# A change to a kernel

A Trainium2 kernel in Tile for eight cores. Each change is traced through the code before it is run; then its result is given, and at the end why.

## The inputs

From the reference program:

~~~python
D_MODEL = 1024
BATCH = 1
SEQ = 2048
DEPTH = 1
HEAD_DIM = 64
A_Q_HEADS = 8
A_KV_HEADS = 2
A_WINDOW = 128
B_GROUPS = ((128, 1), (512, 4), (2048, 16))
B_HEADS_PER_GROUP = 8
A_WIDTH = A_Q_HEADS * HEAD_DIM
B_WIDTH = B_HEADS_PER_GROUP * HEAD_DIM
N_BRANCHES = 2
N_BUCKETS = 32
MAX_DISTANCE = 1024
REL_HEADS = A_Q_HEADS + len(B_GROUPS) * B_HEADS_PER_GROUP
PROJ_SIZES = (A_WIDTH, A_KV_HEADS * HEAD_DIM, A_KV_HEADS * HEAD_DIM,
              len(B_GROUPS) * B_WIDTH, len(B_GROUPS) * B_WIDTH, len(B_GROUPS) * B_WIDTH,
              A_WIDTH, B_WIDTH, N_BRANCHES * D_MODEL)
IN_WIDTH = sum(PROJ_SIZES)
EPS = 1e-6
NEG_INF = -1e30
kernel_name = "hybrid_gated_window_dilated_attention_block"
_drawn_inputs = setup_float32
def setup_float32(seed: int = 0) -> dict:
    key = jax.random.key(0)
    ks = jax.random.split(key, 16)
    f32 = jnp.float32
    x = jax.random.normal(ks[0], (BATCH, SEQ, D_MODEL), f32)
    norm_gain = 1.0 + 0.02 * jax.random.normal(ks[1], (DEPTH, D_MODEL), f32)
    w_in = jax.random.normal(ks[2], (DEPTH, D_MODEL, IN_WIDTH), f32) * D_MODEL ** -0.5
    q_norm_a = 1.0 + 0.02 * jax.random.normal(ks[3], (DEPTH, HEAD_DIM), f32)
    k_norm_a = 1.0 + 0.02 * jax.random.normal(ks[4], (DEPTH, HEAD_DIM), f32)
    q_norm_b = 1.0 + 0.02 * jax.random.normal(ks[5], (DEPTH, HEAD_DIM), f32)
    k_norm_b = 1.0 + 0.02 * jax.random.normal(ks[6], (DEPTH, HEAD_DIM), f32)
    sink_a = 0.5 * jax.random.normal(ks[7], (DEPTH, A_Q_HEADS), f32)
    rel_bias = 0.5 * jax.random.normal(ks[8], (N_BUCKETS, REL_HEADS), f32)
    w_branch_a = jax.random.normal(ks[9], (DEPTH, A_WIDTH, D_MODEL), f32) * A_WIDTH ** -0.5
    w_branch_b = jax.random.normal(ks[10], (DEPTH, B_WIDTH, D_MODEL), f32) * B_WIDTH ** -0.5
    b_merge = 0.1 * jax.random.normal(ks[11], (DEPTH, N_BRANCHES, D_MODEL), f32)
    w_out = jax.random.normal(ks[12], (DEPTH, D_MODEL, D_MODEL), f32) * D_MODEL ** -0.5
    return {"x": x, "norm_gain": norm_gain, "w_in": w_in, "q_norm_a": q_norm_a,
            "k_norm_a": k_norm_a, "q_norm_b": q_norm_b, "k_norm_b": k_norm_b,
            "sink_a": sink_a, "rel_bias": rel_bias, "w_branch_a": w_branch_a,
            "w_branch_b": w_branch_b, "b_merge": b_merge, "w_out": w_out}
def setup_float32(seed=0):
    import zlib
    import numpy as np
    out = dict(_drawn_inputs(seed))
    spreads = {}
    factors = {'norm_gain': 8.0,
     'q_norm_a': 8.0,
     'k_norm_a': 8.0,
     'q_norm_b': 8.0,
     'k_norm_b': 8.0,
     'sink_a': 8.0,
     'rel_bias': 3.027,
     'b_merge': 8.0}
    for name, (base, spread) in spreads.items():
        noise = np.random.default_rng([zlib.crc32(name.encode()), seed]).standard_normal(out[name].shape)
        drawn = base * np.exp(spread * noise) if base else spread * noise
        out[name] = jnp.asarray(drawn.astype(out[name].dtype))
    for name, factor in factors.items():
        out[name] = (out[name] * factor).astype(out[name].dtype)
    return out
def setup_inputs():
    return {k: jnp.asarray(v).astype(jnp.bfloat16) for k, v in setup_float32(0).items()}
~~~

## The kernel

This version passes the check below.

~~~python
import math
import ml_dtypes
import numpy as np
import concourse.bass as bass
from concourse import mybir
from concourse.dve_ops import TENSOR_TENSOR_REDUCE_ADD_MIN
from concourse.kernels.custom_comms.mesh import tile_mesh_alltoall_device
from concourse.libnrt import PhysicalAddress, get_dma_mask_from_physical
from concourse.masks import make_identity
from concourse.replica_groups import logical_to_physical_core_id
F32 = mybir.dt.float32
BF = mybir.dt.bfloat16
FH = mybir.dt.float16
AF = mybir.ActivationFunctionType
OP = mybir.AluOpType
AX = mybir.AxisListType
PSUM = bass.MemoryType.PSUM
DRAM = bass.MemoryType.DRAM
S = 2048
D = 1024
NT = 16
KD = 8
EPS = 1e-6
NEG = -1e30
ALL = [list(range(8))]
DIL = (1, 1, 4, 16)
HALF = (128, 64, 64, 64)
def input_shard_spec():
    return {"sink_a": (None, ("core_a", "core_b", "hbm"))}
def _bucket(rel):
    half = 16
    me = 8
    n = np.abs(rel)
    nf = np.maximum(n, me).astype(np.float32)
    large = me + (
        np.log(nf / np.float32(me)).astype(np.float32)
        / np.float32(math.log(1024 / me))
        * np.float32(half - me)
    ).astype(np.int32)
    large = np.minimum(large, half - 1)
    return (rel > 0).astype(np.int32) * half + np.where(n < me, n, large)
def _onehots():
    oh = np.zeros((33, 4, 512), np.float32)
    j = np.arange(512)
    rel = j - 255
    for g in range(4):
        ok = np.abs(rel) <= HALF[g]
        b = _bucket(rel * DIL[g])
        oh[b[ok], g, j[ok]] = 1.0
        oh[32, g, j[~ok]] = 1.0
    return oh.astype(ml_dtypes.bfloat16)
def kernel(tc, ins, outs):
    nc = tc.nc
    x = ins["x"]
    out = outs[0]
    w_in = ins["w_in"]
    pid = nc.sync.partition_id()
    PE = nc.tensor
    oh_dram = nc.inline_tensor(_onehots(), name="bucket_onehot")
    from contextlib import ExitStack
    with ExitStack() as st:
        cst = st.enter_context(tc.tile_pool(name="cst", bufs=1))
        dram = st.enter_context(tc.tile_pool(name="dram", bufs=1, space=DRAM))
        wk = st.enter_context(tc.tile_pool(name="wk", bufs=2))
        pp = st.enter_context(tc.tile_pool(name="pp", bufs=2, space=PSUM))
        xo = cst.tile([128, 2, D], BF, name="xo")
        po = nc.sync.snap(pid + 0)
        for c in range(4):
            h = c % 2
            nc.sync.dma_start(
                xo[64 * h : 64 * h + 64, c // 2, :],
                x[0, c * 512 : (c + 1) * 512, :].rearrange("(s i) d -> i s d", i=64)[:, bass.ds(po, 1), :].rearrange(
                    "i s d -> i (s d)"))
        rows = cst.tile([32, 128], BF, name="rows")
        nc.vector.memset(rows[:], 0.0)
        nc.sync.dma_start(rows[0:8, :], ins["norm_gain"][0, :].rearrange("(k p) -> k p", p=128))
        wraw = cst.tile([128, KD, 896], BF, name="wraw", tag="w16a")
        kv = (pid >> 2) * 64
        hd = pid * 64
        def load_w(slot, base, o, n):
            o = nc.sync.snap(o)
            for g in range(n):
                nc.sync.dma_start(
                    wraw[:, :, (slot + g) * 64 : (slot + g + 1) * 64],
                    w_in[0, :, base + 512 * g : base + 512 * g + 512][:, bass.ds(o, 64)].rearrange(
                        "(k p) c -> p k c", p=128),
                )
        load_w(0, 0, hd, 1)
        load_w(1, 768, hd, 3)
        load_w(4, 512, kv, 1)
        load_w(5, 2304, hd, 3)
        load_w(8, 640, kv, 1)
        load_w(9, 3840, hd, 3)
        load_w(12, 5376, hd, 2)
        rbh = cst.tile([33, 4], BF, name="rbh")
        nc.vector.memset(rbh[:], NEG)
        nc.sync.dma_start(
            rbh[0:32, :], ins["rel_bias"][:, :].rearrange("b (g h) -> b g h", h=8)[:, :, bass.ds(po, 1)].rearrange(
                "b g h -> b (g h)"))
        oh = cst.tile([33, 4, 512], BF, name="oh", tag="yRA")
        nc.sync.dma_start(oh[:], oh_dram[:, :, :])
        rows2 = cst.tile([32, 128], BF, name="rows2")
        nc.vector.memset(rows2[:], 0.0)
        nc.sync.dma_start(rows2[8:24, :], ins["b_merge"][0].rearrange("g d -> (g d)").rearrange("(k p) -> k p", p=128))
        for col, nm in enumerate(("q_norm_a", "q_norm_b", "k_norm_a", "k_norm_b")):
            nc.sync.dma_start(
                rows2[24 + col : 25 + col, :].rearrange("p (h c) -> p h c", h=2),
                ins[nm][0:1, :].unsqueeze(1).to_broadcast([1, 2, 64]))
        sink_b = cst.tile([128, 1], BF, name="sink_b")
        nc.sync.dma_start(sink_b[:], ins["sink_a"][0:1, 0:1].to_broadcast([128, 1]))
        idf = cst.tile([128, 128], F32, name="idf")
        make_identity(nc, idf[:])
        idb = cst.tile([128, 128], BF, name="idb")
        nc.vector.tensor_copy(idb[:], idf[:])
        idh = cst.tile([128, 128], FH, name="idh")
        nc.vector.tensor_copy(idh[:], idf[:])
        idp = cst.tile([128, 128], BF, name="idp")
        nc.vector.tensor_copy(
            idp[:].rearrange("p (s c i) -> p s c i", s=8, c=4), idf[:].rearrange("p (c s i) -> p s c i", s=8, c=4))
        mhalf = cst.tile([128, 8], F32, name="mhalf")
        nc.gpsimd.memset(mhalf[:], -0.5)
        warm = cst.tile([128, 1], F32, name="warm")
        nc.scalar.activation(warm[:], idf[:, 0:1], AF.Tanh)
        gps = pp.tile([128, 32], BF, name="gps", tag="acc", bufs=1)
        PE.transpose(gps[:], rows[:], idb[0:32, 0:32])
        gain = cst.tile([128, KD], F32, name="gain")
        nc.vector.tensor_copy(gain[:], gps[:, 0:8])
        so = cst.tile([128, 2], F32, name="so")
        ro = cst.tile([128, 2], F32, name="ro")
        hTo = cst.tile([128, 4, 64, KD], FH, name="hTo")
        hT = cst.tile([128, 4, 8, 64 * KD], FH, name="hT", tag="big")
        for j in range(2):
            junk = wk.tile([128, D], BF, name="junk", tag="ptS")
            nc.scalar.activation(junk[:], xo[:, j, :], AF.Square, accum_out=so[:, j : j + 1])
            nc.gpsimd.tensor_scalar(so[:, j : j + 1], so[:, j : j + 1], 1.0 / D, EPS, op0=OP.mult, op1=OP.add)
            nc.gpsimd.tensor_tensor(ro[:, j : j + 1], so[:, j : j + 1], mhalf[:, 0:1], op=OP.pow)
            xh = wk.tile([128, D], FH, name="xh", tag="ptS")
            nc.vector.tensor_scalar_mul(xh[:], xo[:, j, :], ro[:, j : j + 1])
            ps = pp.tile([128, KD, 128], FH, name="xop", tag="tr")
            for k in range(KD):
                PE.transpose(ps[:, k, :], xh[:, k * 128 : (k + 1) * 128], idh[:])
            for h in range(2):
                nc.vector.tensor_tensor(
                    hTo[:, 2 * j + h, :, :].rearrange("p i k -> p k i"), ps[:, :, 64 * h : 64 * h + 64],
                    gain[:].unsqueeze(2).to_broadcast([128, KD, 64]), op=OP.mult)
        with tc.collective(replica_groups=ALL, shared_outs=[hT[:]], sems=4) as cc:
            for c in range(4):
                inc = cc.remote_dma_broadcast_einops(
                    hT[:, c], hTo[:, c].rearrange("p i k -> p (i k)"), remote_sem=cc.sems[c], repeat="R p f -> S p R f")
                cc.wait_inc(cc.sems[c], inc, acquire=[hT[:, c]])
        hTv = hT[:].rearrange("p c r (i k) -> p (c r i) k", k=KD)
        hTov = hTo[:].rearrange("p c i k -> p (c i) k")
        bps = pp.tile([128, 32], BF, name="bps", tag="acc", bufs=1)
        PE.transpose(bps[:], rows2[:], idb[0:32, 0:32])
        cols = cst.tile([128, 32], F32, name="cols")
        nc.vector.tensor_copy(cols[:], bps[:])
        bm = cst.tile([128, 16], F32, name="bm")
        nc.vector.tensor_scalar_mul(bm[:], cols[:, 8:24], 0.5)
        hg = cst.tile([128, 2], F32, name="hg")
        nc.vector.scalar_tensor_tensor(hg[:], cols[:, 24:26], 0.125, cols[:, 26:28], op0=OP.mult, op1=OP.mult)
        sink = cst.tile([128, 1], F32, name="sink")
        nc.vector.tensor_copy(sink[:], sink_b[:])
        kT = cst.tile([128, 2, S], FH, name="kT", tag="kT")
        qz = [cst.tile([128, S], FH, name=f"qz{g}") for g in range(4)]
        for g in range(4):
            lo = 64 if g in (0, 2) else 0
            nc.gpsimd.memset(qz[g][lo : lo + 64, :], 0.0)
        va = cst.tile([128, NT, 66], BF, name="va")
        vs1 = cst.tile([128, 17, 66], BF, name="vs1")
        vs4 = cst.tile([128, 4, 5, 66], BF, name="vs4")
        vs16 = cst.tile([128, 16, 66], BF, name="vs16")
        nc.gpsimd.memset(va[:, :, 64:65], 1.0)
        nc.gpsimd.memset(vs1[:, :, 64:65], 1.0)
        nc.gpsimd.memset(vs4[:, :, :, 64:65], 1.0)
        nc.gpsimd.memset(vs16[:, :, 64:65], 1.0)
        vd = dram.tile([2, S, 64], BF, name="vd")
        sgT = cst.tile([128, 8, 256], BF, name="sgT")
        nd = [cst.tile([128, NT, 66], F32, name=f"nd{g}") for g in range(4)]
        ndd = dram.tile([2, S, 66], F32, name="ndd")
        bias = [None] * 4
        def make_bias(g):
            bsk = dram.tile([128 * 512 + 512], BF, name=f"bsk{g}")
            lhs = wk.tile([33, 128], BF, name="rbrep")
            nc.vector.tensor_copy(lhs[:], rbh[:, g : g + 1].to_broadcast([33, 128]))
            pl = pp.tile([128, 512], F32, name="pl", tag="sc")
            PE.matmul(pl[:], lhs[:], oh[:, g, :], start=True, stop=True)
            lrep = wk.tile([128, 512], BF, name="lrep", tag="sq")
            nc.vector.tensor_copy(lrep[:], pl[:])
            nc.sync.dma_start(bsk[0 : 128 * 512].rearrange("(p j) -> p j", p=128), lrep[:])
            n = 384 if g == 0 else 256
            bt = cst.tile([128, n], BF, name=f"bias{g}")
            c0 = 255 - (128 if g == 0 else 64)
            src = bsk[c0 : c0 + 128 * 511].rearrange("(p j) -> p j", j=511)[:, 0:n]
            nc.sync.dma_start(bt[:], src)
            bias[g] = bt
        qns = {}
        sgs = {}
        def proj_tile(t):
            pq = pp.tile([128, 512], F32, name="pq", tag="pq")
            pv = pp.tile([128, 384], F32, name="pv", tag="pv", bufs=1)
            for k in range(KD):
                lh = hTv[:, t * 128 : (t + 1) * 128, k]
                PE.matmul(pq[:], lh, wraw[:, k, 0:512], start=(k == 0), stop=(k == KD - 1))
                PE.matmul(pv[:], lh, wraw[:, k, 512:896], start=(k == 0), stop=(k == KD - 1))
            vz = wk.tile([128, 6, 64], BF, name="vz", bufs=3)
            nc.scalar.activation(vz[:], pv[:].rearrange("p (h c) -> p h c", c=64), AF.Copy)
            th = wk.tile([128, 2, 64], F32, name="th")
            nc.scalar.activation(th[:], pv[:, 256:384].rearrange("p (h c) -> p h c", c=64), AF.Tanh, scale=0.5)
            sq = wk.tile([128, 512], F32, name="sq")
            nc.scalar.activation(sq[:], pq[:], AF.Square)
            s8 = wk.tile([128, 8], F32, name="s8")
            nc.vector.tensor_reduce(s8[:], sq[:].rearrange("p (h c) -> p h c", c=64), axis=AX.X, op=OP.add)
            nc.gpsimd.tensor_scalar(s8[:], s8[:], 1.0 / 64, EPS, op0=OP.mult, op1=OP.add)
            r8 = wk.tile([128, 8], F32, name="r8")
            nc.gpsimd.tensor_tensor(r8[:], s8[:], mhalf[:, 0:8], op=OP.pow)
            qn = wk.tile([128, 512], FH, name="qn", bufs=4)
            nc.vector.tensor_tensor(
                qn[:].rearrange("p (h c) -> p h c", c=64), pq[:].rearrange("p (h c) -> p h c", c=64),
                r8[:].unsqueeze(2).to_broadcast([128, 8, 64]), op=OP.mult)
            qns[t] = qn
            sg = wk.tile([128, 2, 64], BF, name="sg", bufs=4)
            nc.vector.scalar_tensor_tensor(sg[:], th[:], 1.0, vz[:, 4:6, :], op0=OP.add, op1=OP.mult)
            sgs[t] = sg
            nc.gpsimd.tensor_copy(va[:, t, 0:64], vz[:, 0, :])
            nc.gpsimd.tensor_copy(vs1[(64 if t else 0) : (128 if t else 64), t, 0:64], vz[0:64, 1, :])
            nc.gpsimd.tensor_copy(vs1[0:64, t + 1, 0:64], vz[64:128, 1, :])
            nc.sync.dma_start(
                vd[:, t * 128 : (t + 1) * 128, :].rearrange("g p d -> p g d"), vz[:, 2:4, :])
            if t % 4 == 1:
                c = t // 4
                if c == 0:
                    nc.sync.dma_start(vs4[0:64, :, 0, 0:64], vd[0, 0:256, :].rearrange("(p r) d -> p r d", r=4))
                else:
                    s4 = 512 * c - 256
                    nc.sync.dma_start(
                        vs4[:, :, c, 0:64], vd[0, s4 : s4 + 512, :].rearrange("(p r) d -> p r d", r=4))
            if t == NT - 1:
                nc.sync.dma_start(vs4[0:64, :, 4, 0:64], vd[0, S - 256 : S, :].rearrange("(p r) d -> p r d", r=4))
                nc.sync.dma_start(vs16[:, :, 0:64], vd[1, :, :].rearrange("(p r) d -> p r d", r=16))
        def qk_pair(i):
            cs = slice(i * 256, (i + 1) * 256)
            ps = pp.tile([128, 4, 256], FH, name="qkp", tag="tr")
            for b in range(4):
                for j in range(2):
                    PE.transpose(ps[:, b, j * 128 : (j + 1) * 128], qns[2 * i + j][:, b * 128 : (b + 1) * 128], idh[:])
            nc.vector.tensor_copy(kT[:, :, cs], ps[:, 2:4, :])
            nc.scalar.activation(qz[0][0:64, cs], ps[0:64, 0, :], AF.Copy, scale=hg[0:64, 0:1])
            nc.vector.tensor_scalar_mul(qz[1][64:128, cs], ps[64:128, 0, :], hg[64:128, 1:2])
            nc.scalar.activation(qz[2][0:64, cs], ps[0:64, 1, :], AF.Copy, scale=hg[0:64, 1:2])
            nc.vector.tensor_scalar_mul(qz[3][64:128, cs], ps[64:128, 1, :], hg[64:128, 1:2])
            pst = pp.tile([128, 256], BF, name="sgp", tag="tr")
            for j in range(2):
                PE.transpose(pst[:, j * 128 : (j + 1) * 128], sgs[2 * i + j][:].rearrange("p h c -> p (h c)"), idb[:])
            s0, c = 4 * (i % 2), i // 2
            nc.vector.tensor_scalar_mul(
                sgT[:, s0 : s0 + 4, c * 64 : (c + 1) * 64], pst[:].rearrange("p (s i) -> p s i", i=64), 0.5)
        def a_tile(t):
            k0 = max(0, t - 1)
            k1 = min(NT, t + 2)
            blocks = [((kb - k0) * 128, 128, va[:, kb, 0:65]) for kb in range(k0, k1)]
            return (0, t, qz[0][:, t * 128 : (t + 1) * 128], kT[:, 0, k0 * 128 : k1 * 128],
                    (k1 - k0) * 128, (k0 - t + 1) * 128, blocks)
        def win_tile(g, col, q_ap, k_fn, ln, j, vblk):
            lo = max(0, 128 * j - 64)
            hi = min(ln, 128 * j + 192)
            o = 64 if j == 0 else 128
            blocks = [(0, o, vblk(j, o)), (o, hi - lo - o, vblk(j + 1, hi - lo - o))]
            return (g, col, q_ap, k_fn(lo, hi), hi - lo, lo - (128 * j - 64), blocks)
        def g1_tile(t):
            return win_tile(1, t, qz[1][:, t * 128 : (t + 1) * 128], lambda lo, hi: kT[:, 0, lo:hi], S, t,
                            lambda b, rows: vs1[0:rows, b, 0:65])
        def g4_tile(m):
            j, r = divmod(m, 4)
            k4 = kT[:, 1, :].rearrange("p (n r) -> p r n", r=4)
            q4 = qz[2][:].rearrange("p (n r) -> p r n", r=4)
            return win_tile(2, m, q4[:, r, 128 * j : 128 * (j + 1)], lambda lo, hi: k4[:, r, lo:hi], 512, j,
                            lambda b, rows: vs4[0:rows, r, b, 0:65])
        def g16_tile(r):
            k16 = kT[:, 1, :].rearrange("p (n r) -> p r n", r=16)
            q16 = qz[3][:].rearrange("p (n r) -> p r n", r=16)
            return (3, r, q16[:, r, :], k16[:, r, :], 128, 64, [(0, 128, vs16[:, r, 0:65])])
        def attend(tiles):
            n = len(tiles)
            acc = pp.tile([128, 4, 65], F32, name="acc", tag="acc", bufs=1)
            pt = pp.tile([128, 8, 128], FH, name="ptp", tag="tr")
            bank = None
            probs = []
            for g, col, q_ap, k_ap, nk, b0, blocks in tiles:
                if bank is None or used + nk > 512:
                    bank = pp.tile([128, 512], F32, name="sps", tag="sc")
                    used = 0
                ps = bank[:, used : used + nk]
                used += nk
                PE.matmul(ps, q_ap, k_ap, start=True, stop=True)
                sb = wk.tile([128, 384], F32, name="sb", bufs=4)
                nm = nd[g][:, col, 65:66]
                nc.vector.custom_op(
                    TENSOR_TENSOR_REDUCE_ADD_MIN,
                    out=sb[:, 0:nk], in0=ps, in1=bias[g][:, b0 : b0 + nk],
                    s0=3.0e38, s1=-1.0, accum_out=nm)
                p = wk.tile([128, 384], FH, name="pr", bufs=4)
                nc.scalar.activation(p[:, 0:nk], sb[:, 0:nk], AF.Exp, bias=nm, scale=-1.0)
                probs.append(p)
            nb = 0
            where = []
            for (g, col, q_ap, k_ap, nk, b0, blocks), p in zip(tiles, probs):
                for o, rows, v_ap in blocks:
                    PE.transpose(pt[0:rows, nb, :], p[:, o : o + rows], idh[:])
                    where.append((nb, rows))
                    nb += 1
            ptS = wk.tile([128, 8, 128], FH, name="ptS", bufs=2)
            if all(rows == 128 for _, rows in where):
                nc.vector.tensor_copy(ptS[:, 0:nb, :], pt[:, 0:nb, :])
            else:
                for b, rows in where:
                    nc.vector.tensor_copy(ptS[0:rows, b, :], pt[0:rows, b, :])
            nb = 0
            for i, (g, col, q_ap, k_ap, nk, b0, blocks) in enumerate(tiles):
                for bi, (o, rows, v_ap) in enumerate(blocks):
                    PE.matmul(acc[:, i, :], ptS[0:rows, nb, :], v_ap,
                              start=(bi == 0), stop=(bi == len(blocks) - 1))
                    nb += 1
            gs = [t[0] for t in tiles]
            if all(g == gs[0] for g in gs):
                c0 = tiles[0][1]
                nc.scalar.copy(nd[gs[0]][:, c0 : c0 + n, 0:65], acc[:, 0:n, :])
            else:
                for i, t in enumerate(tiles):
                    nc.scalar.copy(nd[t[0]][:, t[1], 0:65], acc[:, i, :])
        def store_nd(g, c):
            if g == 1:
                d = ndd[0, c * 512 : (c + 1) * 512, :].rearrange("(t p) d -> p t d", p=128)
            else:
                d = ndd[1, c * 512 : (c + 1) * 512, :].rearrange("(p r) d -> p r d", r=4)
            nc.sync.dma_start(d, nd[g][:, 4 * c : 4 * c + 4, :])
        wmg = [None, None]
        def load_wmg(b, tag):
            wmg[b] = cst.tile([128, KD, D], BF, name=f"wmg{b}", tag=tag)
            for i in range(2):
                nc.sync.dma_start(
                    wmg[b][:, :, i * 512 : (i + 1) * 512],
                    w_in[0, :, 6400 + b * D + i * 512 : 6400 + b * D + i * 512 + 512].rearrange(
                        "(k p) c -> p k c", p=128))
        wbr = cst.tile([128, 2, 4, D], BF, name="wbr")
        def load_wbr(b):
            v = ins["w_branch_b" if b else "w_branch_a"][0].rearrange("(u s p) d -> u p s d", u=2, p=64)
            nc.sync.dma_start(wbr[0:64, b], v[b])
            nc.sync.dma_start(wbr[64:128, b], v[1 - b])
        gT = cst.tile([128, 16, 256], FH, name="gT")
        def gate_block(i):
            ps = pp.tile([128, 256], F32, name="mgp", tag="pq")
            for k in range(KD):
                PE.matmul(ps[:], wmg[i // 8][:, k, (i % 8) * 128 : (i % 8 + 1) * 128], hTov[:, :, k],
                          start=(k == 0), stop=(k == KD - 1))
            nc.scalar.activation(gT[:, i, :], ps[:], AF.Tanh, bias=bm[:, i : i + 1], scale=0.5)
        for s in range(NT + 3):
            if s < NT:
                proj_tile(s)
            if s == 0:
                for g in range(4):
                    make_bias(g)
            if s == 3:
                load_wmg(0, "wmg0")
            if s == 6:
                load_wbr(0)
            if s == 9:
                load_wbr(1)
            if s % 2 == 0 and 2 <= s <= NT:
                qk_pair(s // 2 - 1)
            tiles = []
            i = s - 3
            if 0 <= i < NT:
                tiles += [a_tile(i), g1_tile(i)]
            m = s - 8
            if 0 <= m < NT:
                tiles.append(g4_tile(m))
            if tiles:
                attend(tiles)
            if 0 <= i < NT and i % 4 == 3:
                store_nd(1, i // 4)
            if 0 <= m < NT and m % 4 == 3:
                store_nd(2, m // 4)
        load_wmg(1, "big")
        wo = cst.tile([128, KD, D], BF, name="wo", tag="w16a")
        nc.sync.dma_start(wo[:], ins["w_out"][0].rearrange("(k p) c -> p k c", p=128))
        attend([g4_tile(11), g4_tile(12)])
        store_nd(2, 2)
        attend([g4_tile(13), g4_tile(14), g4_tile(15)])
        store_nd(2, 3)
        esk = cst.tile([128, NT], F32, name="esk")
        nc.scalar.activation(esk[:], nd[0][:, :, 65], AF.Exp, bias=sink[:], scale=1.0)
        nc.vector.tensor_tensor(esk[:], esk[:], nd[0][:, :, 64], op=OP.add)
        ca = cst.tile([128, NT], F32, name="ca")
        nc.vector.reciprocal(ca[:], esk[:])
        oa = cst.tile([128, NT, 64], BF, name="oa", tag="qz0")
        nc.gpsimd.tensor_tensor(oa[:], nd[0][:, :, 0:64], ca[:].unsqueeze(2).to_broadcast([128, NT, 64]), op=OP.mult)
        yT = cst.tile([128, 8, 256], BF, name="yT")
        yRA = cst.tile([128, 8, 256], BF, name="yRA", tag="yRA")
        yRB = cst.tile([128, 8, 256], BF, name="yRB")
        for g in range(4):
            attend([g16_tile(r) for r in range(4 * g, 4 * g + 4)])
        for c in range(4):
            yp = pp.tile([128, 512], F32, name="ypa", tag="sc")
            for j in range(4):
                PE.matmul(yp[0:64, j * 128 : (j + 1) * 128], oa[:, 4 * c + j, :], idb[:],
                          start=(j == 0), stop=True, skip_group_check=True)
            o = slice(c * 64, (c + 1) * 64)
            nc.vector.tensor_tensor(
                yT[0:64, :, o], yp[0:64, :].rearrange("p (s i) -> p s i", i=64), sgT[0:64, :, o], op=OP.mult)
        tile_mesh_alltoall_device(tc, yRA[0:64], yT[0:64], replica_groups=ALL)
        nc.scalar.copy(yRA[64:128, 0:4, :], yRA[0:64, 4:8, :])
        l16 = [cst.tile([128, 16, 66], F32, name=f"l16{g}", tag=f"nd{g + 1}") for g in range(2)]
        for g in range(2):
            nc.sync.dma_start(l16[g][:], ndd[g, :, :].rearrange("(p r) d -> p r d", r=16))
        n1, n4, n16 = l16[0], l16[1], nd[3]
        B65 = [128, 16, 65]
        m14 = cst.tile([128, 16], F32, name="m14")
        nc.vector.tensor_tensor(m14[:], n1[:, :, 65], n4[:, :, 65], op=OP.min)
        e2 = cst.tile([128, 2, 16], F32, name="e2")
        nc.vector.tensor_tensor(e2[:, 0], m14[:], n1[:, :, 65], op=OP.subtract)
        nc.vector.tensor_tensor(e2[:, 1], m14[:], n4[:, :, 65], op=OP.subtract)
        nc.scalar.activation(e2[:], e2[:], AF.Exp)
        nc.vector.tensor_tensor(n1[:, :, 0:65], n1[:, :, 0:65], e2[:, 0].unsqueeze(2).to_broadcast(B65), op=OP.mult)
        nc.gpsimd.tensor_tensor(n4[:, :, 0:65], n4[:, :, 0:65], e2[:, 1].unsqueeze(2).to_broadcast(B65), op=OP.mult)
        nc.vector.tensor_tensor(n1[:, :, 0:65], n1[:, :, 0:65], n4[:, :, 0:65], op=OP.add)
        mm = cst.tile([128, 16], F32, name="mm")
        nc.vector.tensor_tensor(mm[:], m14[:], n16[:, :, 65], op=OP.min)
        f2 = cst.tile([128, 2, 16], F32, name="f2")
        nc.vector.tensor_tensor(f2[:, 0], mm[:], m14[:], op=OP.subtract)
        nc.vector.tensor_tensor(f2[:, 1], mm[:], n16[:, :, 65], op=OP.subtract)
        nc.scalar.activation(f2[:], f2[:], AF.Exp)
        dd = cst.tile([128, 2, 16], F32, name="dd")
        nc.vector.tensor_tensor(dd[:, 0], f2[:, 0], n1[:, :, 64], op=OP.mult)
        nc.vector.tensor_tensor(dd[:, 1], f2[:, 1], n16[:, :, 64], op=OP.mult)
        ds = cst.tile([128, 16], F32, name="ds")
        nc.vector.tensor_tensor(ds[:], dd[:, 0], dd[:, 1], op=OP.add)
        nc.vector.reciprocal(ds[:], ds[:])
        nc.vector.tensor_tensor(f2[:], f2[:], ds[:].unsqueeze(1).to_broadcast([128, 2, 16]), op=OP.mult)
        oB = cst.tile([128, 16, 64], BF, name="oB", tag="qz1")
        oC = cst.tile([128, 16, 64], BF, name="oC", tag="qz2")
        yTq = yT[64:128].rearrange("p s (q r) -> p (s q) r", r=16)
        sgTq = sgT[64:128].rearrange("p s (q r) -> p (s q) r", r=16)
        for g in range(4):
            o = slice(4 * g, 4 * g + 4)
            B64 = [128, 4, 64]
            nc.vector.tensor_tensor(oB[:, o], n1[:, o, 0:64], f2[:, 0, o].unsqueeze(2).to_broadcast(B64), op=OP.mult)
            nc.gpsimd.tensor_tensor(oC[:, o], n16[:, o, 0:64], f2[:, 1, o].unsqueeze(2).to_broadcast(B64), op=OP.mult)
            yp = pp.tile([128, 4, 128], F32, name="ypb", tag="sc")
            for j in range(4):
                r = 4 * g + j
                PE.matmul(yp[64:128, j, :], oB[:, r, :], idp[:], start=(j == 0), stop=False, skip_group_check=True)
                PE.matmul(yp[64:128, j, :], oC[:, r, :], idp[:], start=False, stop=True, skip_group_check=True)
            nc.vector.tensor_tensor(
                yTq[:, :, o], yp[64:128].rearrange("p r q -> p q r"), sgTq[:, :, o], op=OP.mult)
        tile_mesh_alltoall_device(tc, yRB[64:128], yT[64:128], replica_groups=ALL)
        for i in range(8):
            gate_block(i)
        taA = cst.tile([128, KD, 256], F32, name="taA")
        for i in range(0, KD, 2):
            pa = pp.tile([128, 2, 256], F32, name="pa", tag="pq")
            for u in range(2):
                for h in range(4):
                    PE.matmul(pa[:, u, :], wbr[:, 0, h, (i + u) * 128 : (i + u + 1) * 128], yRA[:, h, :],
                              start=(h == 0), stop=(h == 3))
            nc.vector.scalar_tensor_tensor(taA[:, i : i + 2], gT[:, i : i + 2, :], 1.0, pa[:], op0=OP.add, op1=OP.mult)
        for i in range(8, 16):
            gate_block(i)
        mT = cst.tile([128, KD, 256], BF, name="mT", tag="kT")
        ob = cst.tile([128, 2, D], BF, name="ob", tag="qz3")
        full = cst.tile([128, 4, 7, 512], BF, name="full", tag="big")
        Pool, SP = mybir.EngineType.Pool, mybir.EngineType.SP
        with tc.collective(replica_groups=ALL, shared_outs=[full[:]], sems=4) as cc:
            cc.wait_entry_barrier(synchronizes=[full[:]])
            for j in range(2):
                js = slice(j * 128, (j + 1) * 128)
                nc.vector.tensor_copy(yRB[0:64, 0:4, js], yRB[64:128, 4:8, js])
                for q in range(2):
                    pb = pp.tile([128, 4, 128], F32, name="pb", tag="tr")
                    for u in range(4):
                        i = 4 * q + u
                        for h in range(4):
                            PE.matmul(pb[:, u, :], wbr[:, 1, h, i * 128 : (i + 1) * 128], yRB[:, h, js],
                                      start=(u == 0 and h == 0), stop=(h == 3), skip_group_check=True)
                    tb = wk.tile([128, 4, 128], F32, name="tb", tag="sq")
                    nc.vector.scalar_tensor_tensor(
                        tb[:], gT[:, 8 + 4 * q : 12 + 4 * q, js], 1.0, pb[:], op0=OP.add, op1=OP.mult)
                    nc.vector.tensor_tensor(mT[:, 4 * q : 4 * q + 4, js], tb[:], taA[:, 4 * q : 4 * q + 4, js], op=OP.add)
                for hf in range(2):
                    cs = slice(hf * 512, (hf + 1) * 512)
                    ps = pp.tile([128, 512], F32, name="op", tag="sc")
                    for k in range(KD):
                        PE.matmul(ps[:], mT[:, k, js], wo[:, k, cs], start=(k == 0), stop=(k == KD - 1))
                    nc.vector.scalar_tensor_tensor(ob[:, j, cs], ps[:], 0.5, xo[:, j, cs], op0=OP.mult, op1=OP.add)
                    n = 2 * j + hf
                    for arm in tc.SwitchCoreId([Pool, SP], n=128):
                        r = arm.logical % 8
                        first = arm.logical - r
                        phys = [logical_to_physical_core_id(first + q, arm.node_id_4) for q in range(8)]
                        masks = [get_dma_mask_from_physical(p, phys[0]) for p in phys]
                        if r:
                            to = PhysicalAddress.from_phys(phys[0])
                            cc.remote_dma(full[:, n, r - 1, :], ob[:, j, cs], remote_sem=cc.sems[n],
                                          pid=to.pnc, routing_id=to.rid, dma_engine_mask=masks[r])
                        else:
                            inc = sum(bin(m).count("1") for m in masks[1:])
                            cc.wait_inc(cc.sems[n], inc, acquire=[full[:, n]])
                            ov = out[0, :, cs].rearrange("(c s i) d -> c i s d", c=4, s=8)
                            for h in range(2):
                                hs = slice(64 * h, 64 * h + 64)
                                nc.sync.dma_start(ov[2 * j + h, :, 0, :], ob[hs, j, cs])
                            for h in range(2):
                                hs = slice(64 * h, 64 * h + 64)
                                nc.sync.dma_start(ov[2 * j + h, :, 1:8, :], full[hs, n])
~~~

## The check

Each version is built for the chip and then run in the instruction-level simulator with its race detector on. The run must end, and the outputs must be finite and agree with the reference within bounds. A version can fail by a data race, a semaphore race, a deadlock, NaN or inf, wrong values, a read of memory that it has not written, or a refusal by the build. The simulator fills memory that was never written with NaN and refuses most reads of bytes that still belong to an earlier tile. Tile gives a tile its slot at its first write; tiles of one tag take their slots in the order in which the code first writes them, while other ready work may be reordered; a deadlock over slots is found when the kernel is built.

## Change 1, to the kernel above

~~~diff
--- before.py
+++ after.py
@@ -54,7 +54,7 @@
     x = ins["x"]
     out = outs[0]
     w_in = ins["w_in"]
-    pid = nc.sync.partition_id()
+    pid = nc.partition_id()
     PE = nc.tensor
     oh_dram = nc.inline_tensor(_onehots(), name="bucket_onehot")
     from contextlib import ExitStack
@@ -77,21 +77,18 @@
         wraw = cst.tile([128, KD, 896], BF, name="wraw", tag="w16a")
         kv = (pid >> 2) * 64
         hd = pid * 64
-        def load_w(slot, base, o, n):
-            o = nc.sync.snap(o)
+        def load_w(eng, slot, base, o, n):
+            o = eng.snap(o)
             for g in range(n):
-                nc.sync.dma_start(
+                eng.dma_start(
                     wraw[:, :, (slot + g) * 64 : (slot + g + 1) * 64],
                     w_in[0, :, base + 512 * g : base + 512 * g + 512][:, bass.ds(o, 64)].rearrange(
                         "(k p) c -> p k c", p=128),
                 )
-        load_w(0, 0, hd, 1)
-        load_w(1, 768, hd, 3)
-        load_w(4, 512, kv, 1)
-        load_w(5, 2304, hd, 3)
-        load_w(8, 640, kv, 1)
-        load_w(9, 3840, hd, 3)
-        load_w(12, 5376, hd, 2)
+        load_w(nc.scalar, 0, 0, hd, 1)
+        load_w(nc.scalar, 1, 768, hd, 3)
+        load_w(nc.scalar, 4, 512, kv, 1)
+        load_w(nc.scalar, 5, 2304, hd, 3)
         rbh = cst.tile([33, 4], BF, name="rbh")
         nc.vector.memset(rbh[:], NEG)
         nc.sync.dma_start(
@@ -143,6 +140,12 @@
                 nc.vector.tensor_tensor(
                     hTo[:, 2 * j + h, :, :].rearrange("p i k -> p k i"), ps[:, :, 64 * h : 64 * h + 64],
                     gain[:].unsqueeze(2).to_broadcast([128, KD, 64]), op=OP.mult)
+        nc.vector.tensor_copy(wraw[:, 0, 512:513], hTo[:, 1, 63, 7:8])
+        for sl in range(9, 14):
+            nc.vector.tensor_copy(wraw[:, 0, sl * 64 : sl * 64 + 1], hTo[:, 1, 63, 7:8])
+        load_w(nc.sync, 8, 640, kv, 1)
+        load_w(nc.sync, 9, 3840, hd, 3)
+        load_w(nc.sync, 12, 5376, hd, 2)
         with tc.collective(replica_groups=ALL, shared_outs=[hT[:]], sems=4) as cc:
             for c in range(4):
                 inc = cc.remote_dma_broadcast_einops(
@@ -195,17 +198,11 @@
             bias[g] = bt
         qns = {}
         sgs = {}
-        def proj_tile(t):
+        def proj_phases(t):
             pq = pp.tile([128, 512], F32, name="pq", tag="pq")
-            pv = pp.tile([128, 384], F32, name="pv", tag="pv", bufs=1)
             for k in range(KD):
                 lh = hTv[:, t * 128 : (t + 1) * 128, k]
                 PE.matmul(pq[:], lh, wraw[:, k, 0:512], start=(k == 0), stop=(k == KD - 1))
-                PE.matmul(pv[:], lh, wraw[:, k, 512:896], start=(k == 0), stop=(k == KD - 1))
-            vz = wk.tile([128, 6, 64], BF, name="vz", bufs=3)
-            nc.scalar.activation(vz[:], pv[:].rearrange("p (h c) -> p h c", c=64), AF.Copy)
-            th = wk.tile([128, 2, 64], F32, name="th")
-            nc.scalar.activation(th[:], pv[:, 256:384].rearrange("p (h c) -> p h c", c=64), AF.Tanh, scale=0.5)
             sq = wk.tile([128, 512], F32, name="sq")
             nc.scalar.activation(sq[:], pq[:], AF.Square)
             s8 = wk.tile([128, 8], F32, name="s8")
@@ -218,6 +215,15 @@
                 qn[:].rearrange("p (h c) -> p h c", c=64), pq[:].rearrange("p (h c) -> p h c", c=64),
                 r8[:].unsqueeze(2).to_broadcast([128, 8, 64]), op=OP.mult)
             qns[t] = qn
+            yield
+            pv = pp.tile([128, 384], F32, name="pv", tag="pv", bufs=1)
+            for k in range(KD):
+                lh = hTv[:, t * 128 : (t + 1) * 128, k]
+                PE.matmul(pv[:], lh, wraw[:, k, 512:896], start=(k == 0), stop=(k == KD - 1))
+            vz = wk.tile([128, 6, 64], BF, name="vz", bufs=3)
+            nc.scalar.activation(vz[:], pv[:].rearrange("p (h c) -> p h c", c=64), AF.Copy)
+            th = wk.tile([128, 2, 64], F32, name="th")
+            nc.scalar.activation(th[:], pv[:, 256:384].rearrange("p (h c) -> p h c", c=64), AF.Tanh, scale=0.5)
             sg = wk.tile([128, 2, 64], BF, name="sg", bufs=4)
             nc.vector.scalar_tensor_tensor(sg[:], th[:], 1.0, vz[:, 4:6, :], op0=OP.add, op1=OP.mult)
             sgs[t] = sg
@@ -237,6 +243,7 @@
             if t == NT - 1:
                 nc.sync.dma_start(vs4[0:64, :, 4, 0:64], vd[0, S - 256 : S, :].rearrange("(p r) d -> p r d", r=4))
                 nc.sync.dma_start(vs16[:, :, 0:64], vd[1, :, :].rearrange("(p r) d -> p r d", r=16))
+            yield
         def qk_pair(i):
             cs = slice(i * 256, (i + 1) * 256)
             ps = pp.tile([128, 4, 256], FH, name="qkp", tag="tr")
@@ -280,9 +287,10 @@
             q16 = qz[3][:].rearrange("p (n r) -> p r n", r=16)
             return (3, r, q16[:, r, :], k16[:, r, :], 128, 64, [(0, 128, vs16[:, r, 0:65])])
         def attend(tiles):
+            for phase in attend_phases(tiles):
+                pass
+        def attend_phases(tiles):
             n = len(tiles)
-            acc = pp.tile([128, 4, 65], F32, name="acc", tag="acc", bufs=1)
-            pt = pp.tile([128, 8, 128], FH, name="ptp", tag="tr")
             bank = None
             probs = []
             for g, col, q_ap, k_ap, nk, b0, blocks in tiles:
@@ -301,6 +309,8 @@
                 p = wk.tile([128, 384], FH, name="pr", bufs=4)
                 nc.scalar.activation(p[:, 0:nk], sb[:, 0:nk], AF.Exp, bias=nm, scale=-1.0)
                 probs.append(p)
+            yield
+            pt = pp.tile([128, 8, 128], FH, name="ptp", tag="tr")
             nb = 0
             where = []
             for (g, col, q_ap, k_ap, nk, b0, blocks), p in zip(tiles, probs):
@@ -314,6 +324,8 @@
             else:
                 for b, rows in where:
                     nc.vector.tensor_copy(ptS[0:rows, b, :], pt[0:rows, b, :])
+            yield
+            acc = pp.tile([128, 4, 65], F32, name="acc", tag="acc", bufs=1)
             nb = 0
             for i, (g, col, q_ap, k_ap, nk, b0, blocks) in enumerate(tiles):
                 for bi, (o, rows, v_ap) in enumerate(blocks):
@@ -327,6 +339,7 @@
             else:
                 for i, t in enumerate(tiles):
                     nc.scalar.copy(nd[t[0]][:, t[1], 0:65], acc[:, i, :])
+            yield
         def store_nd(g, c):
             if g == 1:
                 d = ndd[0, c * 512 : (c + 1) * 512, :].rearrange("(t p) d -> p t d", p=128)
@@ -334,8 +347,12 @@
                 d = ndd[1, c * 512 : (c + 1) * 512, :].rearrange("(p r) d -> p r d", r=4)
             nc.sync.dma_start(d, nd[g][:, 4 * c : 4 * c + 4, :])
         wmg = [None, None]
+        def after_x(dst):
+            nc.gpsimd.tensor_copy(dst, hT[:, 3, 7, 511:512])
         def load_wmg(b, tag):
             wmg[b] = cst.tile([128, KD, D], BF, name=f"wmg{b}", tag=tag)
+            if b == 0:
+                after_x(wmg[b][:, 0, 0:1])
             for i in range(2):
                 nc.sync.dma_start(
                     wmg[b][:, :, i * 512 : (i + 1) * 512],
@@ -344,6 +361,7 @@
         wbr = cst.tile([128, 2, 4, D], BF, name="wbr")
         def load_wbr(b):
             v = ins["w_branch_b" if b else "w_branch_a"][0].rearrange("(u s p) d -> u p s d", u=2, p=64)
+            after_x(wbr[:, b, 0, 0:1])
             nc.sync.dma_start(wbr[0:64, b], v[b])
             nc.sync.dma_start(wbr[64:128, b], v[1 - b])
         gT = cst.tile([128, 16, 256], FH, name="gT")
@@ -353,29 +371,34 @@
                 PE.matmul(ps[:], wmg[i // 8][:, k, (i % 8) * 128 : (i % 8 + 1) * 128], hTov[:, :, k],
                           start=(k == 0), stop=(k == KD - 1))
             nc.scalar.activation(gT[:, i, :], ps[:], AF.Tanh, bias=bm[:, i : i + 1], scale=0.5)
-        for s in range(NT + 3):
+        proj = [proj_phases(t) for t in range(NT)]
+        for s in range(NT + 4):
+            tiles = []
+            i = s - 4
+            if 0 <= i < NT:
+                tiles += [a_tile(i), g1_tile(i)]
+            m = s - 8
+            if 0 <= m < NT:
+                tiles.append(g4_tile(m))
+            att = attend_phases(tiles) if tiles else iter(())
+            next(att, None)
             if s < NT:
-                proj_tile(s)
+                next(proj[s])
+            if s % 2 == 0 and 2 <= s <= NT:
+                qk_pair(s // 2 - 1)
+            next(att, None)
+            if s < NT:
+                next(proj[s])
+            next(att, None)
             if s == 0:
                 for g in range(4):
                     make_bias(g)
-            if s == 3:
+            if s == 2:
                 load_wmg(0, "wmg0")
             if s == 6:
                 load_wbr(0)
             if s == 9:
                 load_wbr(1)
-            if s % 2 == 0 and 2 <= s <= NT:
-                qk_pair(s // 2 - 1)
-            tiles = []
-            i = s - 3
-            if 0 <= i < NT:
-                tiles += [a_tile(i), g1_tile(i)]
-            m = s - 8
-            if 0 <= m < NT:
-                tiles.append(g4_tile(m))
-            if tiles:
-                attend(tiles)
             if 0 <= i < NT and i % 4 == 3:
                 store_nd(1, i // 4)
             if 0 <= m < NT and m % 4 == 3:
@@ -383,9 +406,7 @@
         load_wmg(1, "big")
         wo = cst.tile([128, KD, D], BF, name="wo", tag="w16a")
         nc.sync.dma_start(wo[:], ins["w_out"][0].rearrange("(k p) c -> p k c", p=128))
-        attend([g4_tile(11), g4_tile(12)])
-        store_nd(2, 2)
-        attend([g4_tile(13), g4_tile(14), g4_tile(15)])
+        attend([g4_tile(m) for m in range(12, 16)])
         store_nd(2, 3)
         esk = cst.tile([128, NT], F32, name="esk")
         nc.scalar.activation(esk[:], nd[0][:, :, 65], AF.Exp, bias=sink[:], scale=1.0)
@@ -453,18 +474,16 @@
             nc.vector.tensor_tensor(
                 yTq[:, :, o], yp[64:128].rearrange("p r q -> p q r"), sgTq[:, :, o], op=OP.mult)
         tile_mesh_alltoall_device(tc, yRB[64:128], yT[64:128], replica_groups=ALL)
-        for i in range(8):
+        for i in range(16):
             gate_block(i)
         taA = cst.tile([128, KD, 256], F32, name="taA")
         for i in range(0, KD, 2):
-            pa = pp.tile([128, 2, 256], F32, name="pa", tag="pq")
+            pa = pp.tile([128, 2, 256], F32, name="pa", tag="tr")
             for u in range(2):
                 for h in range(4):
                     PE.matmul(pa[:, u, :], wbr[:, 0, h, (i + u) * 128 : (i + u + 1) * 128], yRA[:, h, :],
                               start=(h == 0), stop=(h == 3))
             nc.vector.scalar_tensor_tensor(taA[:, i : i + 2], gT[:, i : i + 2, :], 1.0, pa[:], op0=OP.add, op1=OP.mult)
-        for i in range(8, 16):
-            gate_block(i)
         mT = cst.tile([128, KD, 256], BF, name="mT", tag="kT")
         ob = cst.tile([128, 2, D], BF, name="ob", tag="qz3")
         full = cst.tile([128, 4, 7, 512], BF, name="full", tag="big")
~~~

### Trace

1. Hunks in order.
 - `pid = nc.partition_id()` replaces the SP-only form; feeds `po`, `kv`, `hd`.
 - `load_w` gains `eng`; slots 0-7 of `wraw` load from ACT. Slots 8-13 move below the norm loop, behind six one-column Vector copies from `hTo` into `wraw`.
 - `proj_tile` becomes `proj_phases`: `pq` work, yield, `pv` work, yield.
 - `attend` becomes a driver of `attend_phases`: scores, transposes, values. `ptp` and `acc` are created later.
 - `after_x` adds GpSimd copies of one `hT` column into `wmg0` and `wbr`.
 - The main loop has NT+4 trips; window lag goes from 3 to 4; `load_wmg(0)` moves to s=2.
 - The tail handles g4 tiles 12..15 in one call and drops `store_nd(2, 2)`.
 - All 16 gates precede `taA`; `pa` moves from tag `pq` to `tr`.

2. Partition id. `load_w` does `o = eng.snap(o)` on the engine that issues the DMA, and `po` is still snapped on SP. ACT therefore needs the id in its own registers, which an id taken on `nc` rather than on `nc.sync` is there to give. How that call fills the registers lies outside the printed code. ACT is a legal issuer of plain DMAs: the Trainium skill's DMA page lists SP and ACT as the HWDGE issuers. There is no cast, since `wraw` and `w_in` are both bf16.

3. `wraw` coverage. ACT loads slot 0, slots 1-3, slot 4 and slots 5-7. SP loads slot 8, slots 9-11 and slots 12-13. That makes 14 slots, 896 columns, with the same base offsets as before. Is any slot loaded from two engines? No, the ranges are disjoint.

4. The gating copies. `nc.vector.tensor_copy(wraw[:, 0, 512:513], hTo[:, 1, 63, 7:8])` reads index 1 of 4, 63 of 64, 7 of 8, in bounds. With j=0, h=1 the loop writes `hTo[:, 2 * j + h]` = `hTo[:, 1]` whole, so the source is written earlier in program order. Both sides are [128,1] in SBUF, and fp16 to bf16 is an ordinary Vector conversion. Columns 512, 576, 640, 704, 768 and 832 are each overwritten by a later `load_w`. Could a copy land after the DMA? The writes overlap on one tile, so the generated semaphores order them. Could SP block something that `hTo` needs? `xo` and `rows` are loaded by SP earlier, and `hTo` needs no later SP DMA. No cycle.

5. `after_x`. `hT[:, 3, 7, 511:512]` is in bounds for [128,4,8,512]. Its bytes arrive from the broadcast, and `cc.wait_inc(cc.sems[c], inc, acquire=[hT[:, c]])` with c=3 covers them before any `after_x` in the code. GpSimd touches SBUF only. Does a call come after `hT` has given up tag `big`? The calls are at s=2, 6 and 9; `load_wmg(1, "big")` follows the loop and skips the copy through `if b == 0`. The seeded columns `wmg[0][:, 0, 0:1]` and `wbr[:, b, 0, 0:1]` are then overwritten by the DMAs: both partition halves of `wbr[:, b]`, and the first 512-column piece of `wmg0`. Closed.

6. Phase order within a trip: scores(s), proj first half(s), `qk_pair` on even s, transposes(s), proj second half(s), values(s). Scores now precede `qk_pair` of the same trip. Does `a_tile(i)` with i=s-4 read a `kT` column not yet written? It needs tiles through i+1 = s-3. For even s the last pair came at s-2 and wrote tiles s-4 and s-3: just enough. For odd s the pair at s-1 reaches s-2. At s=4, tiles 0 and 1 come from s=2. At s=19, i=15 stops at tile 15, written at s=16. `g1_tile` needs the same reach, up to 128t+192. `qz` needs only tile i.

7. `g4_tile(m)`, m=s-8=4j+r. Its keys end at position 4(128j+192) = 512j+768, so tiles through 4j+5. In the tightest trip, r=0, s=4j+8 is even and pairs before it reach s-3 = 4j+5. Exactly covered. At s=8, m=0 uses keys 0..191 at stride 4, positions below 768, tiles 0-5; the pair at s=6 wrote 4 and 5. Queries are tiles 4j..4j+3. For j=2 (s=16): tiles through 13, written at s=14. Closed.

8. Values. Phase 3 reads `va` and `vs1` of tiles through s-3, written by second halves in earlier trips. For t=0 the read is `vs1[0:64, 0]`, the half that tile 0 writes. For `vs4`, block j+1 is loaded at t=4j+5, and its use is at s≥4j+8. Block 4 loads at t=15, before the tail's tiles 12..15. `vs16` also loads at t=15, before the g16 calls.

9. Generators. `proj_phases` yields twice and gets two `next` calls per trip. `attend_phases` yields three times and gets three. For s<4, `iter(())` with a default does nothing. `bias` is filled at s=0, before the first scores at s=4. `qk_pair` at s reads `sgs` and `qns` of s-2 and s-1, whose second halves ended by trip s-1.

10. Slots. Is any tile held across a later first write of its tag that needs its slot?
 - `qn`, 4 slots: s-2, s-1 and s live together, 3.
 - `sg`, 4 slots: at most 2 are live at the pair.
 - `pr`, 4 slots: 3 in the loop, 4 in the tail, all read in the same call's transposes.
 - `sb` is read by its own Exp.
 - `sc`: a 384 opens one bank, g1 256 opens another, g4 256 fills it to 512; both are read in phase 1.
 - `tr`: `qkp` and `sgp` are finished inside `qk_pair` before `ptp`; `ptp` is read before the yield.
 - `ptS` is held across proj's second half, which takes none of that tag.
 - `pv` and `acc`, one buffer each, open and close inside one phase.
 No backward dependency appears.

11. PSUM total: `acc` 1, `tr` 2, `sc` 2, `pq` 2, `pv` 1, eight banks as before. `pa` is 2×256 fp32 = 2048 bytes, one bank. Its u=1 start clears the bank's bits after the u=0 sum is complete; the PSUM page says bits are cleared, not data, so u=0 stays intact. `pq` and `pv` groups sit in different banks.

12. Tail counts. The loop reaches m=11 at s=19, so `store_nd(2, 2)` now happens inside (m%4==3), together with `store_nd(1, 3)` at i=15. Tiles 12..15: nk=192 each, two per `sc` bank; 8 transposed blocks fit `ptp` and 4 columns fit `acc`. Block heights are 128 and 64, so the per-block copy branch writes only the rows later read. `nd[2][:, 12:16]` is then stored. All 16 columns of each group are complete.

13. Gates and late tags. Gates 8-15 read `wmg1`, loaded after the loop; `full` takes `big` later than all of them. `hTov` is `hTo`, never released early. `pa` follows every `ptp` and precedes `pb` in tag `tr`. `wo` takes `w16a` after the last `wraw` matmul at s=15. `oa` takes `qz0` after the `a_tile` at s=19. The collectives keep their order on each core.

14. Weighing. The riskiest reads are the scores at even s, which touch `kT` up to column (s-2)·128 before that trip's `qk_pair`; the pair at s-2, `nc.vector.tensor_copy(kT[:, :, cs], ps[:, 2:4, :])`, closes them with nothing to spare. The seeded columns are always overwritten by ordered DMAs. What remains open is the unseen body of `nc.partition_id()`. The forecast is a pass.

Verdict before the run: it passes the check (chance of passing: 86 in 100).

### Result

The version passed the check.

## Why change 1 passed

A near version deadlocked:

~~~text
concourse.bass_interp.DeadlockException: Deadlock detected!
Tile wmg1_1660 (needed by I-1663, InstDMACopy from kernel.py::356) is waiting for a slot of tag 'big' of pool 'cst' (bufs=1); all of that tag's slots are held by hT_165.
Tile pb_2648 (needed by I-2649, InstMatmult from kernel.py::504) is waiting for a slot of tag 'tr' of pool 'pp' (bufs=2); all of that tag's slots are held by pb_2201, pb_2221.
If the tiles on a line above must be live at the same time, raise bufs= for their tag or give some of them another tag.
Core 0, ins I-1662, InstDMACopy from kernel.py::356 deadlocked waiting for instruction I-1661, InstTensorCopy from kernel.py::351 to complete in instruction I-1662
[cut]
~~~

From that version to this one:

~~~diff
--- before.py
+++ after.py
@@ -352,5 +352,6 @@
         def load_wmg(b, tag):
             wmg[b] = cst.tile([128, KD, D], BF, name=f"wmg{b}", tag=tag)
-            after_x(wmg[b][:, 0, 0:1])
+            if b == 0:
+                after_x(wmg[b][:, 0, 0:1])
             for i in range(2):
                 nc.sync.dma_start(
@@ -372,7 +373,7 @@
             nc.scalar.activation(gT[:, i, :], ps[:], AF.Tanh, bias=bm[:, i : i + 1], scale=0.5)
         proj = [proj_phases(t) for t in range(NT)]
-        for s in range(NT + 3):
+        for s in range(NT + 4):
             tiles = []
-            i = s - 3
+            i = s - 4
             if 0 <= i < NT:
                 tiles += [a_tile(i), g1_tile(i)]
@@ -384,8 +385,6 @@
             if s < NT:
                 next(proj[s])
-            if s % 2 == 1 and s >= 3:
-                qk_pair((s - 3) // 2)
-            if s == NT:
-                qk_pair(NT // 2 - 1)
+            if s % 2 == 0 and 2 <= s <= NT:
+                qk_pair(s // 2 - 1)
             next(att, None)
             if s < NT:
@@ -408,7 +407,5 @@
         wo = cst.tile([128, KD, D], BF, name="wo", tag="w16a")
         nc.sync.dma_start(wo[:], ins["w_out"][0].rearrange("(k p) c -> p k c", p=128))
-        attend([g4_tile(11), g4_tile(12)])
-        store_nd(2, 2)
-        attend([g4_tile(13), g4_tile(14), g4_tile(15)])
+        attend([g4_tile(m) for m in range(12, 16)])
         store_nd(2, 3)
         esk = cst.tile([128, NT], F32, name="esk")
~~~

The place most easily broken is the reuse of tag `big`. `hT` and `wmg1` share it in pool `cst`, where `bufs=1`. The rule the message shows at work: a tile gets its slot at its first write, and that slot frees only after every access to the old holder.

In the near version, `after_x(wmg[b][:, 0, 0:1])` ran for both b. For b = 1 its copy was the first write of `wmg1` and also a read of `hT[:, 3, 7, 511:512]`. The copy needed the slot of the tile it was still reading, so neither could go first. The message reports `wmg1_1660` waiting for tag `big`, held by `hT_165`, and I-1662, an InstDMACopy, waiting for I-1661, an InstTensorCopy at line 351. The first hunk puts `def load_wmg(b, tag):` on line 352 and its `nc.sync.dma_start(` on line 356, so line 351 is the body of `after_x` and I-1661 is this copy. The waiting `pb_2648` is likely a consequence.

Here `if b == 0:` leaves `wmg1` with only weight DMAs, which read no `hT`. The other lines of the repair move `qk_pair`, the window lag and the tail, and touch neither `hT` nor `wmg1`. The remaining `hT` readers, the `hTv` matmuls and the copies at s = 2, 6 and 9, come earlier in the code. `wmg0` keeps its copy safely because it has tag `wmg0`. The kernel before the change had no such copy at all.

On a chip. No chip run of this version is shown, and a pass in the simulator leaves that open.

The trace in hindsight. Step 5 decided it: it named `load_wmg(1, "big")` after the loop and the `if b == 0` that skips the copy. It asked whether `hT` had already given up the tag, and did not spell out the cycle of one copy reading the old holder while waiting for its slot; step 10's slot list leaves out `big`, and step 14 ranked the `kT` reads above it. Recounted, the `kT` reach (tile s-3 at even s), the eight PSUM banks, and the tail's 8 blocks hold. Step 2 rested on the unseen body of `nc.partition_id()`; the pass settles that doubt for the simulator only.

To carry over. When a copy is added to delay a load by reading an earlier tile, check whether its destination shares a single-buffer tag with that tile: a first write that reads the slot's present holder can never start.
